# A change to a kernel

A Trainium2 kernel in Tile. Each change is traced through the code before it is run; then its result is given, and at the end why.

## The inputs

From the reference program:

~~~python
D_MODEL = 1024
BATCH = 1
SEQ = 256
DEPTH = 2
N_EVEN = (DEPTH + 1) // 2
N_ODD = DEPTH // 2
RMS_EPS = 1e-6
GDN_HEADS = 4
GDN_DK = 128
GDN_DV = 128
GDN_QK_W = GDN_HEADS * GDN_DK
GDN_V_W = GDN_HEADS * GDN_DV
GDN_CONV = 4
GDN_CHUNK = 64
POOL_WINDOWS = (2, 4, 8, 16)
POOL_GROUPS = len(POOL_WINDOWS)
POOL_GROUP_W = 128
POOL_W = POOL_GROUPS * POOL_GROUP_W
EVEN_QKV = 2 * GDN_QK_W + GDN_V_W
EVEN_IN = EVEN_QKV + GDN_V_W + 2 * GDN_HEADS + POOL_W
EVEN_OUT = GDN_V_W + POOL_W
DIL_PATTERNS = ((128, 1), (512, 4), (2048, 16))
ATT_GROUPS = len(DIL_PATTERNS)
ATT_HEADS = 8
ATT_DH = 128
ATT_W = ATT_HEADS * ATT_DH
ODD_IN = ATT_GROUPS * 3 * ATT_W
ATT_BLOCK = 128
D_FF = 2816
FFN_CONV = 3
GRID_W = 64
CTX_LEN = 256
Q_BLOCK = 128
EPS = 1e-6
ROPE_THETA = 10000.0
A_HEADS = 6
A_KV_HEADS = 2
A_GROUP = A_HEADS // A_KV_HEADS
A_HEAD_DIM = 128
A_Q_WIDTH = A_HEADS * A_HEAD_DIM
A_KV_WIDTH = A_KV_HEADS * A_HEAD_DIM
B_GROUPS = 4
B_GROUP_DIM = 64
C_HEADS = 8
C_QK_DIM = 64
def setup_inputs(seed=0):
    out = dict(first_inputs(seed))
    for name, value in second_inputs(seed + 1).items():
        if name != "x":
            out[name + "_2"] = value
    return out
def setup_inputs(seed=0):
    import zlib
    import numpy as np
    out = dict(_drawn_inputs(seed))
    spreads = {}
    factors = {'norm_mix': 4.188,
     'norm_ffn': 3.589,
     'gdn_norm': 7.6,
     'att_q_norm': 8.0,
     'att_k_norm': 8.0,
     'ffn_conv_b': 8.0,
     'c_lambda_q2_2': 8.0,
     'c_lambda_k2_2': 8.0,
     'b_ada_2': 3.149,
     'a_q_gain_2': 8.0,
     'a_k_gain_2': 8.0,
     'b_gain_2': 4.051,
     'w_group_2': 3.149,
     'b_group_2': 8.0,
     'w_router_2': 3.728,
     'b_router_2': 7.594,
     'w_gate_2': 2.824}
    for name, (base, spread) in spreads.items():
        noise = np.random.default_rng([zlib.crc32(name.encode()), seed]).standard_normal(out[name].shape)
        drawn = base * np.exp(spread * noise) if base else spread * noise
        out[name] = jnp.asarray(drawn.astype(out[name].dtype))
    for name, factor in factors.items():
        out[name] = (out[name] * factor).astype(out[name].dtype)
    return out
~~~

## The kernel

This version passes the check below. Parts that the changes do not touch are left out, as marked.

~~~python
import math
from contextlib import ExitStack
import numpy as np
import concourse.bass as bass
import concourse.tile as tile
from concourse import mybir
from concourse._compat import with_exitstack
F32 = mybir.dt.float32
F32R = mybir.dt.float32r
I32 = mybir.dt.int32
AF = mybir.ActivationFunctionType
ALU = mybir.AluOpType
AX = mybir.AxisListType
PSUM = bass.MemoryType.PSUM
DRAM = bass.MemoryType.DRAM
P = 128
D = 1024
KT = 8
T = 256
# ... lines 20 to 25 stand in the diff
LAM_INIT = 0.8 - 0.6 * math.exp(-0.3)
def _vec_layout():
    cols, at = {}, 0
    for name, n in (("c", 8), ("c2", 8), ("cc", 8), ("ada_b", 96), ("b_ada", 96), ("norm_mix", 16),
                    ("norm_ffn", 16), ("final", 8), ("gconv", 48), ("gdn_norm", 1), ("pool_scale", 4),
                    ("aq", 1), ("ak", 1), ("fconv", 132), ("fconvb", 44), ("a_q2", 1), ("a_k2", 1),
                    ("head_gain", 1), ("lam", 4), ("alog", 4), ("dtb", 4), ("rbias", 40)):
        cols[name] = (at, at + n)
        at += n
    return cols, at
VEC, NVEC = _vec_layout()
_CONSTS = (("ident", 128), ("triu", 128), ("striu", 128), ("iota", 128), ("iota4", 4), ("iota16", 16),
# ... lines 38 to 43 left out
    out, at = {}, 0
# ... lines 45 to 48 left out
def _rope_consts(dim):
# ... lines 50 to 68 left out
    return np.kron(np.eye(n, dtype=np.float32), rot).T.copy(), np.tile(cos, (n, 1)), np.tile(sin, (n, 1))
def _constants():
    i = np.arange(P)
    c = {
        "ident": np.eye(P),
# ... lines 74 to 83 left out
        same = (i[:, None] // (2 * b)) == (i[None, :] // (2 * b))
# ... lines 85 to 90 left out
    for qb, nk, name in ((0, 128, "rel0"), (1, 256, "rel1")):
        r = np.zeros((P, 3, nk), np.float32)
        qi = qb * P + i[:, None]
# ... lines 94 to 113 left out
def _chunks(w, kt, cw):
    k, n = w.shape
    nk, nc = k // (P * kt), n // cw
    a = w.reshape(nk, kt, P, nc, cw).transpose(3, 0, 2, 1, 4)
    return np.ascontiguousarray(a).reshape(nc * nk, P, kt * cw)
def _fm(v):
    return v.reshape(-1, P).T
def prepare(inputs):
# ... lines 122 to 154 left out
    qk = np.ascontiguousarray(w[:, :, :2].transpose(0, 3, 2, 1, 4)).reshape(D, 8 * 768)
    out["od_qk"] = _chunks(qk, KT, 256)
# ... lines 157 to 163 left out
    out["o2_q"] = _chunks(np.ascontiguousarray(w[:, :1024]), KT, 256)
    out["o2_k"] = _chunks(np.ascontiguousarray(w[:, 1024:2048]), KT, 256)
    out["o2_v"] = _chunks(np.ascontiguousarray(w[:, 2048:]), KT, 256)
    out["o2_out"] = _chunks(x["w_out_odd_2"][0], KT, 256)
    for l in range(2):
# ... lines 169 to 171 left out
        for n, kt, nk, cw in (("w_gate_2", 4, 2, 512), ("w_up_2", 4, 2, 512), ("w_down_2", 2, 2, 1024)):
            a = x[n][l].reshape(NE, nk, kt, P, cw).transpose(0, 1, 3, 2, 4).reshape(NE, nk, P, kt * cw)
            parts.append(a)
# ... lines 175 to 177 left out
def kernel_body(ctx: ExitStack, tc: tile.TileContext, a: dict, out: bass.AP, dbg: dict):
    nc = tc.nc
    s_, g_, t_ = nc.scalar, nc.gpsimd, nc.tensor
# ... lines 181 to 196 left out
    v_ = Fenced(nc.vector)
    q_ = Fenced(nc.sync)
    cp = ctx.enter_context(tc.tile_pool(name="cp", bufs=1))
    sm = ctx.enter_context(tc.tile_pool(name="sm", bufs=4))
# ... lines 201 to 203 left out
    def nm(s):
        uid[0] += 1
        return f"{s}_{uid[0]}"
    def psum(tag="acc"):
        return ps.tile([P, 512], F32, tag=tag, name=nm(tag), bufs={"acc": 2, "sc": 2, "tr": 4}[tag])
# ... lines 209 to 214 left out
    C = {k: kb[:, s:e] for k, (s, e) in lay.items()}
    vec = cp.tile([P, NVEC], F32, name="vec")
    nc.sync.dma_start(vec, a["vecs"])
    V = {k: vec[:, s:e] for k, (s, e) in VEC.items()}
    ident = C["ident"]
# ... lines 220 to 230 left out
    W = {"raw": ctx.enter_context(tc.tile_pool(name="wr", bufs=4)),
         "hi": ctx.enter_context(tc.tile_pool(name="wh", bufs=3))}
# ... lines 233 to 236 left out
        raw = W[pool].tile([P, 2048], F32, tag="raw", name=nm("raw"))
# ... lines 238 to 240 left out
        raw, e = re
        hi = W[pool].tile([P, 2048], F32R, tag="hi", name=nm("hi"))
# ... lines 243 to 249 left out
        def add(self, *srcs):
            self.seq += srcs
# ... lines 252 to 262 left out
    ws_ = Stream()
    fetch = ws_.get
    def split_small(pool, name, src, n):
        raw = pool.tile([P, n], F32, name=nm(name))
        nc.sync.dma_start(raw, src)
        hi = pool.tile([P, n], F32R, name=nm(name + "h"))
        lo = pool.tile([P, n], F32R, name=nm(name + "l"))
        s_.copy(hi, raw)
        v_.tensor_tensor(lo, raw, hi.bitcast(F32), op=ALU.subtract)
        return hi, lo
    def mm3(o, lh, ll, rh, rl, first, last):
        t_.matmul(o, lh, rh, start=first, stop=False)
        t_.matmul(o, lh, rl, start=False, stop=False)
        t_.matmul(o, ll, rh, start=False, stop=last)
    def block_fm(o, wh, wl, b, cw, kt, xh, xl, k0=0, first=True, last=True,
                 order=None):
        wh3 = wh.rearrange("p (k c) -> p k c", c=cw)
        wl3 = wl.rearrange("p (k c) -> p k c", c=cw)
        for i, k in enumerate(order or range(kt)):
            mm3(o, wh3[:, k, b * P:(b + 1) * P], wl3[:, k, b * P:(b + 1) * P], xh[:, k0 + k, :], xl[:, k0 + k, :],
                first and i == 0, last and i == kt - 1)
# ... lines 284 to 290 left out
    class Ada:
# ... lines 292 to 305 left out
        def flush(self):
            for i, sl in self.pending:
                v_.tensor_tensor(self.mods[i][:, sl], self.mods[i][:, sl], self.bias[:, sl], op=ALU.add)
            self.pending = []
        def step(self):
# ... lines 311 to 317 left out
            for b in range(2):
                m = 2 * self.at + b
                w = raw[:, b, :]
                for i in act:
                    col = self.mods[i][:, m:m + 1]
                    if i == 0:
                        o = w if len(act) == 1 else W["ada1"].tile([P, D], F32, tag="junk", name=nm("junk"))
                        v_.scalar_tensor_tensor(o, w, 1.0, self.rows[i], op0=ALU.mult, op1=ALU.mult, accum_out=col)
                    else:
                        g_.tensor_tensor(w, w, self.rows[i], op=ALU.mult)
                        s_.activation(w, w, AF.Copy, accum_out=col)
            self.flush()
            if self.at % 4 == 3:
                self.pending = [(i, slice(self.at // 4 * 8, self.at // 4 * 8 + 8)) for i in act]
# ... lines 332 to 336 left out
    def pump(n=1):
        for _ in range(n):
# ... lines 339 to 342 left out
    def pump_until(i, at=24):
        while adas[i].at < at:
# ... lines 345 to 347 left out
    class Side:
        width = 1
        def __init__(self):
            self.gens, self.turn = [], 0
        def add(self, g):
            self.gens.append(g)
        def tick(self, n=1):
            for _ in range(n):
                if not self.gens:
                    return
                self.turn += 1
                g = self.gens[self.turn % min(self.width, len(self.gens))]
                if next(g, self) is self:
                    self.gens.remove(g)
        def drain(self):
            while self.gens:
                self.tick()
    side = Side()
    def mod(i, which, c):
        return adas[i].mods[which][:, c * 8:(c + 1) * 8]
    def one_plus(sc, gain=None):
        t = cp.tile([P, KT], F32, name=nm("mA"))
        if gain is None:
            v_.tensor_scalar(t, sc, 1.0, None, op0=ALU.add)
        else:
            v_.scalar_tensor_tensor(t, sc, 1.0, gain, op0=ALU.add, op1=ALU.mult)
        return t
    def rsqrt(src, n, scale, eps):
        vv = sm.tile([P, 16], F32, tag="rs_v", name=nm("rsv"))[:, :n]
        hh = sm.tile([P, 16], F32, tag="rs_h", name=nm("rsh"))[:, :n]
        yi = sm.tile([P, 16], I32, tag="rs_y", name=nm("rsy"), bufs=8)[:, :n]
        tt = sm.tile([P, 16], F32, tag="rs_t", name=nm("rst"))[:, :n]
        pp = sm.tile([P, 16], F32, tag="rs_p", name=nm("rsp"))[:, :n]
        v_.tensor_scalar(vv, src, scale, eps, op0=ALU.mult, op1=ALU.add)
        v_.tensor_scalar(yi, vv.bitcast(I32), -0.5, float(0x5F3759DF), op0=ALU.mult, op1=ALU.add)
        v_.tensor_scalar(hh, vv, -0.5, None, op0=ALU.mult)
        y = yi.bitcast(F32)
        v_.tensor_tensor(tt, y, y, op=ALU.mult)
        v_.tensor_tensor(tt, tt, hh, op=ALU.mult)
        v_.scalar_tensor_tensor(y, tt, 1.5, y, op0=ALU.add, op1=ALU.mult)
        v_.tensor_tensor(tt, y, y, op=ALU.mult)
        v_.tensor_tensor(tt, tt, vv, op=ALU.mult)
        v_.tensor_scalar(pp, tt, 0.375, -1.25, op0=ALU.mult, op1=ALU.add)
        v_.tensor_tensor(tt, tt, pp, op=ALU.mult)
# ... lines 392 to 394 left out
    nq = ctx.enter_context(tc.tile_pool(name="nq", bufs=3))
    class Norm:
# ... lines 397 to 409 left out
        def finish(self):
            y = rsqrt(self.st[:, 0:2], 2, 1.0 / D, 1e-6)
            self.row = psum("tr")
            for tb in range(2):
                bcast_cols(self.row[:, tb * P:(tb + 1) * P], y[:, tb:tb + 1])
            return self
    def norm_f32(nrm, A, B, h):
        row = nrm.finish().row
        for k in range(KT):
            v_.scalar_tensor_tensor(h[:, k, :], nrm.x[:, k, :], A[:, k:k + 1], row[:, :T], op0=ALU.mult, op1=ALU.mult)
            s_.activation(h[:, k, :], h[:, k, :], AF.Identity, bias=B[:, k:k + 1])
    def norm_mod(nrm, A, B, hh, hl):
        row = nrm.finish().row
        tmps = {}
        for k in range(KT + 1):
            if k < KT:
                tmps[k] = nq.tile([P, T], F32, tag="ntmp", name=nm("ntmp"))
                v_.scalar_tensor_tensor(tmps[k], nrm.x[:, k, :], A[:, k:k + 1], row[:, :T], op0=ALU.mult, op1=ALU.mult)
                s_.activation(hh[:, k, :], tmps[k], AF.Identity, bias=B[:, k:k + 1])
            if k > 0:
                v_.scalar_tensor_tensor(hl[:, k - 1, :], tmps.pop(k - 1), B[:, k - 1:k], hh[:, k - 1, :].bitcast(F32),
                                        op0=ALU.add, op1=ALU.subtract)
    def hilo(hi, lo, src):
        s_.copy(hi, src)
        v_.tensor_tensor(lo, src, hi.bitcast(F32), op=ALU.subtract)
    def proj_add(cat_h, cat_l, streams, each=None, order=None):
        nt = cat_h.shape[-1]
        for j in range(4):
            wh, wl = fetch()
            for b in range(2):
                o = psum("sc" if b else "acc")
                block_fm(o[:, :nt], wh, wl, b, 256, KT, cat_h, cat_l, order=order)
                m = 2 * j + b
                for x, g, t0, nrm in streams:
                    v_.scalar_tensor_tensor(x[:, m, :], o[:, t0:t0 + T], g[:, m:m + 1], x[:, m, :], op0=ALU.mult,
# ... lines 445 to 448 left out
    ws_.add(*[a["ev_in"][j] for j in range(10)], *[a["ev_out"][j] for j in range(4)])
    def add_ffn(l):
        ws_.add(*[a[f"up{l}"][j] for j in range(22)], *[a[f"down{l}"][j] for j in range(16)])
    add_ffn(0)
    for h in range(8):
        ws_.add(*[a["od_qk"][3 * h + j] for j in range(3)], *[a["od_v"][2 * h + j] for j in range(2)])
    ws_.add(*[a["od_out"][j] for j in range(4)])
    add_ffn(1)
    ws_.add(a["e2_qk"][0], a["e2_vf"][0], a["e2_qk"][1], a["e2_qk"][2], a["e2_vf"][1], a["e2_qk"][3],
            *[a["e2_out"][j] for j in range(4)])
    dyn = {}
    def add_moe(l, n_static):
        n = NE + n_static
        def src(j, i):
            return a[f"moe{l}"][j, i] if j < NE else (lambda: dyn[(l, j - NE)](i))
        for j in range(n + 1):
            if j < n:
                ws_.add(*[src(j, i) for i in range(4)])
            if j > 0:
                ws_.add(*[src(j - 1, i) for i in range(4, 6)])
# ... lines 469 to 476 stand in the diff
        print("ADA", tag, [q.at for q in adas])
    first_norm = Norm(xT).all().finish()
    bst = ExitStack()
    bap = bst.enter_context(tc.tile_pool(name="bap", bufs=1, side="right"))
    bah, bal = split_small(bap, "ba", a["ev_ba"], 64)
    pump_until(0, 8)
    pw = bap.tile([P, 4, P], F32, name="pw")
    nc.scalar.dma_start(pw.rearrange("p g c -> p (g c)"), a["pool_w"])
    with ExitStack() as st:
        eo = st.enter_context(tc.tile_pool(name="eo", bufs=1))
# ... lines 487 to 490 left out
        ep = st3.enter_context(tc.tile_pool(name="ep", bufs=1))
        hh = ep.tile([P, KT, T], F32R, name="e_hh")
        hl = ep.tile([P, KT, T], F32R, name="e_hl")
        A = one_plus(mod(0, 0, 1), V["norm_mix"][:, 0:8])
        norm_mod(first_norm, A, mod(0, 0, 0), hh, hl)
# ... lines 496 to 505 left out
        def gates():
            o = psum("sc")
            for k in range(KT):
                mm3(o[:8, :T], bah[:, k * 8:(k + 1) * 8], bal[:, k * 8:(k + 1) * 8], hh[:, k, :], hl[:, k, :], k == 0,
                    k == KT - 1)
            baF = ep.tile([8, T], F32, name="baF")
            s_.copy(baF, o[:8, :T])
            pt = psum("tr")
            for tb in range(2):
                t_.transpose(pt[:, tb * 8:tb * 8 + 8], baF[:, tb * P:(tb + 1) * P], ident[:8, :8])
            yield
            ba = ep.tile([P, 2, 8], F32, name="ba")
            v_.tensor_copy(ba.rearrange("p a b -> p (a b)"), pt[:, :16])
            s_.activation(beta, ba[:, :, 0:4], AF.Exp, scale=-1.0)
# ... lines 520 to 523 left out
            s_.activation(sp, sp, AF.Exp, scale=-1.0)
            s_.activation(sp, sp, AF.Ln, bias=1.0)
            ea = ep.tile([P, 4], F32, name="ea")
            s_.activation(ea, V["alog"], AF.Exp)
            yield
            v_.tensor_scalar(beta, beta, 1.0, None, op0=ALU.add)
            v_.reciprocal(beta, beta)
# ... lines 531 to 537 left out
            yield
            v_.tensor_copy(gc.rearrange("p a b -> p (a b)"), pt[:, :12])
            v_.tensor_tensor(kd, gc[:, 2, :], gc[:, 0, :], op=ALU.subtract)
            s_.activation(kd, kd, AF.Exp)
            s_.activation(neg1, gc[:, 1, :], AF.Exp)
            yield
            v_.tensor_scalar(neg1, neg1, -1.0, None, op0=ALU.mult)
        def pooling():
            prev = pf
            for lv in range(4):
# ... lines 548 to 554 left out
                g_.tensor_tensor(pf[:, lv, :], mean, pf[:, lv, :], op=ALU.subtract)
# ... lines 556 to 559 left out
        def w2k(name, tag, bufs=1):
# ... lines 561 to 565 left out
        def mm4(lhs, rhs, tag="sc"):
# ... lines 567 to 570 left out
        def tr4(src):
            o = psum("tr")
            for h in range(4):
                t_.transpose(o[:, h * P:(h + 1) * P], src(h), ident)
            return o
        def gdn():
            y = rsqrt(stq[:, 0:16], 16, 1.0, 1e-6)
            yq = sm.tile([P, 16], F32, name=nm("yq"))
            v_.tensor_scalar(yq[:, 0:8], y[:, 0:8], GDN_SCALE, None, op0=ALU.mult)
            v_.tensor_copy(yq[:, 8:16], y[:, 8:16])
            for m in range(4, 12, 2):
# ... lines 582 to 585 left out
                yield
# ... lines 587 to 589 left out
            for n in range(2):
                tsl = slice(n * P, (n + 1) * P)
# ... lines 592 to 597 left out
                kk = mm4(lambda h: qkv[:, 4 + h, tsl], lambda h: qkv[:, 4 + h, tsl])
                qk = mm4(lambda h: qkv[:, 4 + h, tsl], lambda h: qkv[:, h, tsl])
                yield
                for h in range(4):
                    v_.tensor_scalar(DT[:, h, :], row[:, h * P:(h + 1) * P], gc[:, n, h:h + 1], 0.0, op0=ALU.subtract,
                                     op1=ALU.min)
                if n == 1:
                    s_.activation(flat(eg), row, AF.Exp)
                s_.activation(DT, DT, AF.Exp)
                yield
# ... lines 608 to 610 left out
                v_.tensor_tensor(IT[:, n], blocks(qk), DT, op=ALU.mult)
            R = [w2k("R", f"R{n}") for n in range(2)]
            Tm = [w2k("T", f"T{n}") for n in range(2)]
            def masked(lv, n):
                X = w2k("X", f"X{n}", 2)
                g_.tensor_tensor(X, LT[:, n], masks[:, lv:lv + 1, :].to_broadcast([P, 4, P]), op=ALU.mult)
                return X
            Xn = [masked(0, n) for n in range(2)]
            yield
            for n in range(2):
                v_.scalar_tensor_tensor(R[n], Xn[n], -1.0, ident[:, None, :].to_broadcast([P, 4, P]), op0=ALU.mult,
                                        op1=ALU.add)
                s_.copy(flat(Tm[n]), tr4(lambda h: R[n][:, h, :]))
            Xn = [masked(1, n) for n in range(2)]
            yield
            for lv in range(1, 7):
                X = Xn
# ... lines 628 to 630 left out
                for n in range(2):
                    py = mm4(lambda h: X[n][:, h, :], lambda h: Tm[n][:, h, :], "tr")
                    Y.append(w2k("Y", f"Y{n}"))
                    s_.copy(flat(Y[n]), py)
                yield
# ... lines 636 to 642 left out
            def vt(n, h):
# ... lines 644 to 677 left out
        for j in range(10):
            wh, wl = fetch()
# ... lines 680 to 711 left out
        ep = st.enter_context(tc.tile_pool(name="ez", bufs=1))
        cath = ep.tile([P, KT, T], F32R, name="e_cath")
        catl = ep.tile([P, KT, T], F32R, name="e_catl")
# ... lines 715 to 721 left out
        for g in range(0, 4, 2):
# ... lines 723 to 725 left out
            for i in range(2):
                sc, oi = V["pool_scale"][:, g + i:g + i + 1], o[:, i * T:(i + 1) * T]
# ... lines 728 to 741 left out
        proj_add(cath, catl, [(xT, mod(0, 0, 2), 0, nrm)], each=lambda j: pump(j % 2))
# ... lines 743 to 746 left out
    def ffn(l, nrm, ups, downs, each=None):
        with ExitStack() as st:
            fp = st.enter_context(tc.tile_pool(name=f"fp{l}", bufs=1))
            ah = fp.tile([P, 22, T], F32R, name=f"f_ah{l}")
            al = fp.tile([P, 22, T], F32R, name=f"f_al{l}")
            hh = fp.tile([P, KT, T], F32R, name=f"f_hh{l}")
            hl = fp.tile([P, KT, T], F32R, name=f"f_hl{l}")
# ... lines 754 to 757 left out
            for j in range(22):
                wh, wl = fetch()
# ... lines 760 to 767 left out
                s_.activation(gt, og[:, :T], AF.Identity, scale=cw[:, b0 + 44 + j:b0 + 45 + j],
                              bias=cb[:, l * 22 + j:l * 22 + j + 1])
# ... lines 770 to 775 left out
                at = fp.tile([P, T], F32, tag="at", name=nm("at"), bufs=2)
# ... lines 777 to 781 left out
            for m in range(8):
                o = psum()
                for half in range(2):
                    wh, wl = fetch()
# ... lines 786 to 794 left out
    with ExitStack() as st:
        op_ = st.enter_context(tc.tile_pool(name="odp", bufs=1))
        K = load_consts(op_, "k_att", _ACONSTS)
        hh = op_.tile([P, KT, T], F32R, name="d_hh")
        hl = op_.tile([P, KT, T], F32R, name="d_hl")
        cath = op_.tile([P, KT, T], F32R, name="d_cath")
        catl = op_.tile([P, KT, T], F32R, name="d_catl")
# ... lines 802 to 806 left out
        def attend(h, qk, vv, stp):
# ... lines 808 to 817 left out
            def scores(qb):
                nk = (qb + 1) * P
                sps = [psum("sc"), psum("sc") if qb else None]
                out = []
                for g in range(3):
                    i, j = (0, g) if qb == 0 else divmod(g, 2)
                    o = sps[i][:, j * nk:(j + 1) * nk]
                    t_.matmul(o, qk[:, g, qb * P:(qb + 1) * P], qk[:, 3 + g, :nk], start=True, stop=True)
                    out.append(o)
                return out
            def soft(qb, sps):
                nk = (qb + 1) * P
                sc = op_.tile([P, 3, T], F32, tag="s_sc", name=nm("sc"), bufs=2)[:, :, :nk]
                for g in range(3):
                    v_.scalar_tensor_tensor(sc[:, g, :], sps[g], rq[:, g * 2 + qb:g * 2 + qb + 1], rel[qb][:, g, :],
                                            op0=ALU.mult, op1=ALU.add)
                mx = sm.tile([P, 1], F32, tag="mx", name=nm("mx"))
                v_.tensor_reduce(mx, sc, AX.XY, ALU.max)
                v_.tensor_scalar(mx, mx, -slope, None, op0=ALU.mult)
                pe = op_.tile([P, 3, T], F32, tag="s_pe", name=nm("pe"), bufs=2)[:, :, :nk]
                ls = sm.tile([P, 1], F32, tag="ls", name=nm("ls"))
                s_.activation(pe, sc, AF.Exp, scale=slope, bias=mx, accum_out=ls)
                return pe, ls
            def turn(qb, pe, ls):
                v_.reciprocal(ls, ls)
                v_.tensor_scalar(pe, pe, ls, None, op0=ALU.mult)
                pT = op_.tile([P, 6, P], F32, tag="s_pT", name=nm("pT"), bufs=2)
                for i0 in range(0, 3 * (qb + 1), 3):
                    tr = psum("tr")
                    for i in range(i0, i0 + 3):
                        g, kb_ = divmod(i, qb + 1)
                        t_.transpose(tr[:, (i - i0) * P:(i - i0 + 1) * P], pe[:, g, kb_ * P:(kb_ + 1) * P], ident)
                    s_.copy(pT[:, i0:i0 + 3, :].rearrange("p a b -> p (a b)"), tr[:, :3 * P])
                return pT
            def values(qb, pT):
                oT = psum("tr")
                nblk = 3 * (qb + 1)
                for i in range(nblk):
                    g, kb_ = divmod(i, qb + 1)
                    t_.matmul(oT[:, :P], vv[:, kb_, g, :], pT[:, i, :], start=(i == 0), stop=(i == nblk - 1))
                return oT
# ... lines 859 to 861 left out
            s0 = scores(0)
            yield
            p0 = soft(0, s0)
            yield
            s1 = scores(1)
            t0 = turn(0, *p0)
            yield
            p1 = soft(1, s1)
            o0 = values(0, t0)
            yield
            t1 = turn(1, *p1)
# ... lines 873 to 877 left out
        for h in range(8):
            qk = op_.tile([P, 6, T], F32, tag="qk", name=nm("qk"), bufs=2)
            vv = op_.tile([P, 2, 3, P], F32, tag="vv", name=nm("vv"), bufs=2)
            stp = psum("tr")
            for j in range(3):
                wh, wl = fetch()
# ... lines 884 to 896 left out
            for i in range(2):
                wh, wl = fetch()
                w3h = wh.rearrange("p (k c) -> p k c", c=384)
                w3l = wl.rearrange("p (k c) -> p k c", c=384)
                for tb in range(2):
                    for k in range(4):
                        kt = i * 4 + k
                        tsl = slice(tb * P, (tb + 1) * P)
# ... lines 905 to 909 left out
            side.drain()
            side.add(attend(h, qk, vv, stp))
        side.drain()
# ... lines 913 to 919 left out
    hp = cst.enter_context(tc.tile_pool(name="e2x", bufs=1, side="right"))
# ... lines 921 to 927 left out
    with ExitStack() as st:
        qp = st.enter_context(tc.tile_pool(name="e2p", bufs=1))
        cat = qp.tile([P, KT, 2 * T], F32, name="q_cat")
        hp = cst.enter_context(tc.tile_pool(name="e2h", bufs=1, side="right"))
# ... lines 932 to 934 left out
        hp = st2.enter_context(tc.tile_pool(name="e2k", bufs=1))
# ... lines 936 to 941 left out
        vt = hp.tile([P, 4, 256], F32, name="q_v")
        gf = cat[:, 6:8, :].rearrange("p m (b c) -> p m b c", b=4)
        def w2k(name):
            return hp.tile([P, 2 * T], F32, tag="w2k", name=nm(name), bufs=4)
# ... lines 946 to 963 left out
            u = hp.tile([P, T], F32, tag="ru", name=nm("ru"), bufs=2)
# ... lines 965 to 967 left out
        def keys(b, o):
            hg = cat[:, 6 + b, :]
# ... lines 970 to 1007 left out
        def query(h, o):
            hg = cat[:, h, :]
# ... lines 1010 to 1017 left out
        def unit(h, hg, rq, blocks):
            kv, n = h // 3, len(blocks)
            sp_ = psum("sc")
            nk = blocks[0][2]
            for i, (tb, k0, _) in enumerate(blocks):
                t_.matmul(sp_[:, i * nk:(i + 1) * nk], hg[:, tb * P:(tb + 1) * P], kk[:, kv, k0:k0 + nk], start=True,
                          stop=True)
            yield
            pe = w2k("pe")
            mx = sm.tile([P, 2], F32, tag="mx2", name=nm("mx"))
            ls = sm.tile([P, 2], F32, tag="ls2", name=nm("ls"))
            tb0 = blocks[0][0]
            v_.tensor_reduce(mx[:, :n], sp_.rearrange("p (n k) -> p n k", n=n), AX.X, ALU.max)
            v_.scalar_tensor_tensor(mx[:, :n], mx[:, :n], -1.0, rq[:, tb0:tb0 + n], op0=ALU.mult, op1=ALU.mult)
            for i in range(n):
                s_.activation(pe[:, i * nk:(i + 1) * nk], sp_[:, i * nk:(i + 1) * nk], AF.Exp,
                              scale=rq[:, tb0 + i:tb0 + i + 1], bias=mx[:, i:i + 1], accum_out=ls[:, i:i + 1])
            yield
            v_.reciprocal(ls[:, :n], ls[:, :n])
            for i in range(n):
                v_.tensor_scalar(pe[:, i * nk:(i + 1) * nk], pe[:, i * nk:(i + 1) * nk], ls[:, i:i + 1], None,
                                 op0=ALU.mult)
            tr = psum("tr")
            for i in range(4):
                t_.transpose(tr[:, i * P:(i + 1) * P], pe[:, i * P:(i + 1) * P], ident)
            pT = hp.tile([P, 4, P], F32, tag="pT", name=nm("pT"), bufs=4)
            s_.copy(pT.rearrange("p a b -> p (a b)"), tr)
            yield
            oT = psum("tr")
            nkb = nk // P
            for i, (tb, k0, _) in enumerate(blocks):
                for kb_ in range(nkb):
                    t_.matmul(oT[:, i * P:(i + 1) * P], vt[:, k0 // P + kb_, kv * P:(kv + 1) * P], pT[:, i * nkb + kb_, :],
                              start=(kb_ == 0), stop=(kb_ == nkb - 1))
            s_.copy(cat[:, h, tb0 * P:(tb0 + n) * P], oT[:, :n * P])
        def tok_proj(evac):
            wh, wl = fetch()
            w3h = wh.rearrange("p (k c) -> p k c", c=256)
            w3l = wl.rearrange("p (k c) -> p k c", c=256)
            for tb in (2, 3, 0, 1):
                xh, xl = (hhc, hlc) if tb > 1 else (hhl, hll)
                o = psum()
                tsl = slice(tb % 2 * P, (tb % 2 + 1) * P)
# ... lines 1061 to 1064 left out
        side.width = 4
        wh, wl = fetch()
# ... lines 1067 to 1072 left out
        for j in range(3):
            wh, wl = fetch()
# ... lines 1075 to 1085 left out
        qp = cst.enter_context(tc.tile_pool(name="e2c", bufs=1, side="right"))
        cath = qp.tile([P, KT, 2 * T], F32R, name="q_cath")
        catl = qp.tile([P, KT, 2 * T], F32R, name="q_catl")
        side.drain()
# ... lines 1090 to 1104 left out
    def moe(l, streams):
# ... lines 1106 to 1123 left out
        with ExitStack() as rs:
# ... lines 1125 to 1128 left out
            for i, (nrm, A, B, g) in enumerate(streams):
# ... lines 1130 to 1136 left out
                for tb in range(2):
# ... lines 1138 to 1143 left out
                    r0 = i * T + tb * P
# ... lines 1145 to 1258 left out
            for c in range(1, TB):
# ... lines 1260 to 1262 left out
                tt(ok, ok, nov, ALU.subtract)
# ... lines 1264 to 1269 left out
            for j in range(NV):
                pick = rp.tile([P, 4, nov_n], F32, tag="pick", name=nm("pick"), bufs=2)
                v_.scalar_tensor_tensor(pick, pos3, float(j), tab3, op0=ALU.is_equal, op1=ALU.mult)
                v_.tensor_reduce(otab[:, :, j], pick, AX.X, ALU.add)
# ... lines 1274 to 1277 left out
        wk = xs_.enter_context(tc.tile_pool(name=f"wk{l}", bufs=1))
# ... lines 1279 to 1282 left out
        def transpose_in(xg):
            xh = wk.tile([P, KT, P], F32R, tag="xh", name=nm("xh"), bufs=2)
            xl = wk.tile([P, KT, P], F32R, tag="xl", name=nm("xl"), bufs=2)
            for k4 in range(0, KT, 4):
                tr = psum("tr")
                for k in range(k4, k4 + 4):
                    t_.transpose(tr[:, (k - k4) * P:(k - k4 + 1) * P], xg[:, k * P:(k + 1) * P], ident)
                sl = slice(k4, k4 + 4)
                hilo(xh[:, sl, :].rearrange("p a b -> p (a b)"), xl[:, sl, :].rearrange("p a b -> p (a b)"), tr)
            return xh, xl
        def up_proj(xin, get):
            o = psum()
            for i in range(2):
                w = get()
                w3h = w[0].rearrange("p (k c) -> p k c", c=512)
                w3l = w[1].rearrange("p (k c) -> p k c", c=512)
                for k in range(4):
                    kt = 4 * i + k
                    mm3(o, xin[0][:, kt, :], xin[1][:, kt, :], w3h[:, k, :], w3l[:, k, :], kt == 0, kt == 7)
# ... lines 1302 to 1307 left out
        def act_t(sg):
            tr = psum("tr")
            for k in range(4):
                t_.transpose(tr[:, k * P:(k + 1) * P], sg[:, k * P:(k + 1) * P], ident)
            ah = wk.tile([P, 4, P], F32R, tag="ah", name=nm("ah"), bufs=2)
            al = wk.tile([P, 4, P], F32R, tag="al", name=nm("al"), bufs=2)
            hilo(ah.rearrange("p a b -> p (a b)"), al.rearrange("p a b -> p (a b)"), tr)
            return ah, al
        def down_proj(act, get, gcol, scol):
            ob = wk.tile([P, D], F32, tag="ob", name=nm("ob"), bufs=2)
            po = [psum("sc"), psum("sc")]
            for i in range(2):
                w = get()
                w3h = w[0].rearrange("p (k c) -> p k c", c=1024)
                w3l = w[1].rearrange("p (k c) -> p k c", c=1024)
                for half in range(2):
                    c0 = half * 512
                    for k in range(2):
                        kt = 2 * i + k
                        mm3(po[half], act[0][:, kt, :], act[1][:, kt, :], w3h[:, k, c0:c0 + 512],
                            w3l[:, k, c0:c0 + 512], kt == 0, kt == 3)
            for half in range(2):
                s_.activation(ob[:, half * 512:(half + 1) * 512], po[half], AF.Copy, scale=gcol)
# ... lines 1331 to 1335 left out
        tiles = [dict(g=idx[:, 0, e:e + 1], s=idx[:, 1, e:e + 1], w=gate[:, e:e + 1]) for e in range(NE)]
        for j in range(n_static):
            tiles.append(dict(g=oidx[:, 0, j:j + 1], s=oidx[:, 1, j:j + 1], w=ogate[:, j:j + 1]))
# ... lines 1339 to 1343 left out
        for j in range(n + 1):
            t = tiles[j] if j < n else None
            p = tiles[j - 1] if j > 0 else None
            if t is not None:
                pg = up_proj(t["xin"], fetch)
            if p is not None:
                p["act"] = act_t(p["sg"])
            if t is not None:
                pu = up_proj(t["xin"], fetch)
# ... lines 1353 to 1357 left out
            if p is not None:
                down_proj(p["act"], fetch, p["w"], p["s"])
        W["loop"] = xs_.enter_context(tc.tile_pool(name=f"lp{l}", bufs=1))
# ... lines 1361 to 1376 left out
        xs_.close()
        wk = ms.enter_context(tc.tile_pool(name=f"yk{l}", bufs=1))
        yys = []
        for b in range(TB):
            yys.append(wk.tile([P, 2, D], F32, name=nm("yy")))
# ... lines 1382 to 1387 left out
        for i, (nrm, A, B, g) in enumerate(streams):
            x = nrm.x
            new = Norm(x)
            for k2 in range(0, KT, 2):
                o = psum("sc" if k2 % 4 else "acc").rearrange("p (a b t) -> p a b t", a=2, b=2)
                for k in range(2):
                    for tb in range(2):
                        t_.transpose(o[:, k, tb, :], yys[2 * i + tb][:, 0, (k2 + k) * P:(k2 + k + 1) * P], ident)
# ... lines 1396 to 1398 left out
                                            x[:, kk_, :], op0=ALU.mult, op1=ALU.add)
                    new.feed(kk_)
            out_norms.append(new)
        ms.close()
        return out_norms
    nrmx, nrmc = moe(0, [(nrmx, one_plus(mod(2, 0, 4)), mod(2, 0, 3), mod(2, 0, 5)),
                      (nrmc, one_plus(mod(2, 1, 4)), mod(2, 1, 3), mod(2, 1, 5))])
    dump("x_moe0", xT.rearrange("p k t -> p (k t)"))
    dump("c_moe0", ctxT.rearrange("p k t -> p (k t)"))
# ... lines 1408 to 1492 stand in the diff
            v_.tensor_scalar(sq, sq, -2.0 ** 60, None, op0=ALU.max)
            v_.tensor_tensor(sq, sq, sq, op=ALU.mult)
            v_.tensor_reduce(ssq, sq, AX.X, ALU.add)
            fin = sm.tile([P, 2], F32, tag="fin", name=nm("fin"))
            v_.tensor_scalar(fin, ssq, 2.0 ** 64, 2.0 ** -32, op0=ALU.is_lt, op1=ALU.mult)
# ... lines 1498 to 1541 stand in the diff
    for k in range(KT):
        v_.scalar_tensor_tensor(xT[:, k, :], xT[:, k, :], V["final"][:, k:k + 1], row[:, :T], op0=ALU.mult,
                                op1=ALU.mult)
        if k % 2:
            nc.sync.dma_start(out[:, (k - 1) * T:(k + 1) * T], xT[:, k - 1:k + 1, :].rearrange("p k t -> p (k t)"))
GDN_SCALE = 128.0 ** -0.5
def build(arrays, dbg_shapes=None):
    import concourse.bacc as _bacc
    import concourse.tile as _tile
    nc = _bacc.Bacc("TRN2", target_bir_lowering=False, num_devices=1)
# ... lines 1552 to 1565 left out
~~~

## The check

Each version is built for the chip and then run in the instruction-level simulator with its race detector on. The run must end, and the outputs must be finite and agree with the reference within bounds. A version can fail by a data race, a semaphore race, a deadlock, NaN or inf, wrong values, a read of memory that it has not written, or a refusal by the build. The simulator fills memory that was never written with NaN and refuses most reads of bytes that still belong to an earlier tile. Tile gives a tile its slot at its first write; tiles of one tag take their slots in the order in which the code first writes them, while other ready work may be reordered; a deadlock over slots is found when the kernel is built.

## Change 1, to the kernel above

~~~diff
--- before.py
+++ after.py
@@ -20,6 +20,10 @@
 NE = 16
 FENCE = 0
 LATER = 50
+O2 = (("q", 0), ("k", 0), ("q", 1), ("k", 1), ("v", 0), ("q", 2), ("k", 2), ("v", 1), ("q", 3), ("k", 3), ("v", 2),
+      ("v", 3))
+O2T = (2, 3)
+PT3 = 4
 EXTRA = 1
 E2P = (1, 1, 1, 3)
 BIG = 1.0e30
@@ -469,8 +473,8 @@
     STATIC = (3, 2)
     add_moe(0, STATIC[0])
     ws_.stop()
-    for j in range(4):
-        ws_.add(a["o2_q"][j], a["o2_k"][j], a["o2_v"][j])
+    for what, j in O2:
+        ws_.add(a["o2_" + what][j])
     ws_.add(*[a["o2_out"][j] for j in range(4)])
     add_moe(1, STATIC[1])
     def where(tag):
@@ -1408,85 +1412,80 @@
     with ExitStack() as st:
         dp = st.enter_context(tc.tile_pool(name="o2k", bufs=1))
         K = load_consts(dp, "k_odd", _OCONSTS)
-        cath = dp.tile([P, KT, T], F32R, name="o_cath")
-        catl = dp.tile([P, KT, T], F32R, name="o_catl")
         hst = ExitStack()
         hp = hst.enter_context(tc.tile_pool(name="o2h", bufs=1, side="right"))
         hh = hp.tile([P, KT, 2 * T], F32R, name="o_hh")
         hl = hp.tile([P, KT, 2 * T], F32R, name="o_hl")
         norm_mod(nrmx, one_plus(mod(3, 0, 1)), mod(3, 0, 0), hh[:, :, :T], hl[:, :, :T])
         norm_mod(nrmc, one_plus(mod(3, 1, 1)), mod(3, 1, 0), hh[:, :, T:], hl[:, :, T:])
-        lam2 = dp.tile([P, 2], F32, name="lam2")
+        small = dp.tile([P, 6], F32, name="small")
+        lam2, el, nlam, hg = small[:, 0:2], small[:, 2:4], small[:, 4:5], small[:, 5:6]
         lv = V["lam"].rearrange("p (a b) -> p a b", b=2)
         v_.tensor_tensor(lam2, lv[:, :, 0], lv[:, :, 1], op=ALU.mult)
         pt = psum("tr")
         t_.matmul(pt[:, 0:2], ones, lam2, start=True, stop=True)
-        el = dp.tile([P, 2], F32, name="el")
         s_.activation(el, pt[:, 0:2], AF.Exp)
-        nlam = dp.tile([P, 1], F32, name="nlam")
         v_.scalar_tensor_tensor(nlam, el[:, 1:2], LAM_INIT, el[:, 0:1], op0=ALU.subtract, op1=ALU.subtract)
-        hg = sm.tile([P, 1], F32, name="hg")
         v_.tensor_scalar(hg, V["head_gain"], 1.0 - LAM_INIT, None, op0=ALU.mult)
         vt = dp.tile([P, 4, D], F32, name="o_v")
-        def attend(h, qk):
+        qks = dp.tile([P, 8, 3 * T], F32, name="o_qk")
+        done = [0] * 8
+        turns = [0]
+        def attend(h):
+            qk = qks[:, h, :]
             pr = psum("tr")
             t_.matmul(pr, K["rot_c"], qk[:, :2 * T], start=True, stop=True)
             yield
             two = qk[:, :2 * T].rearrange("p (a b) -> p a b", a=2)
-            u = dp.tile([P, 2, T], F32, tag="ru", name=nm("ru"), bufs=1)
+            u = dp.tile([P, 2 * T], F32, tag="pe0", name=nm("ru"), bufs=3)
+            u = u.rearrange("p (a b) -> p a b", a=2)
             v_.tensor_tensor(u, pr.rearrange("p (a b) -> p a b", a=2), K["sin_c"][:, None, :].to_broadcast([P, 2, T]),
                              op=ALU.mult)
             v_.tensor_tensor(two, two, K["cos_c"][:, None, :].to_broadcast([P, 2, T]), op=ALU.mult)
             v_.tensor_tensor(two, two, u, op=ALU.add)
-            def scores(qb):
-                out = []
-                for m in range(2):
-                    sp_ = psum("sc")
-                    r0 = 64 * m
-                    t_.matmul(sp_, qk[r0:r0 + 64, qb * P:(qb + 1) * P], qk[r0:r0 + 64, T:], start=True, stop=True)
-                    out.append(sp_)
-                return out
-            def soft(sps):
-                mx = sm.tile([P, 2], F32, tag="mx2", name=nm("mx"))
-                ls = sm.tile([P, 2], F32, tag="ls2", name=nm("ls"))
-                pes = [dp.tile([P, 512], F32, tag=f"pe{m}", name=nm("pe"), bufs=2) for m in range(2)]
-                for m in range(2):
-                    v_.tensor_reduce(mx[:, m:m + 1], sps[m], AX.X, ALU.max)
-                v_.tensor_scalar(mx, mx, -0.125, None, op0=ALU.mult)
-                for m in range(2):
-                    s_.activation(pes[m], sps[m], AF.Exp, scale=0.125, bias=mx[:, m:m + 1], accum_out=ls[:, m:m + 1])
-                return pes, ls
-            def turn(pes, ls):
-                v_.reciprocal(ls, ls)
-                v_.tensor_tensor(ls[:, 1:2], ls[:, 1:2], nlam, op=ALU.mult)
-                v_.tensor_scalar(pes[0], pes[0], ls[:, 0:1], None, op0=ALU.mult)
-                v_.scalar_tensor_tensor(pes[0], pes[1], ls[:, 1:2], pes[0], op0=ALU.mult, op1=ALU.add)
-                tr = psum("tr")
-                for kb_ in range(4):
-                    t_.transpose(tr[:, kb_ * P:(kb_ + 1) * P], pes[0][:, kb_ * P:(kb_ + 1) * P], ident)
-                pT = dp.tile([P, 4, P], F32, tag="pT3", name=nm("pT"), bufs=2)
-                s_.copy(pT.rearrange("p a b -> p (a b)"), tr)
-                return pT
-            oS = dp.tile([P, 2, P], F32, tag="oS", name=nm("oS"), bufs=2)
-            def values(qb, pT):
-                o = psum("tr")
-                for kb_ in range(4):
-                    t_.matmul(o[:, :P], pT[:, kb_, :], vt[:, kb_, h * P:(h + 1) * P], start=(kb_ == 0),
-                              stop=(kb_ == 3))
-                s_.copy(oS[:, qb, :], o[:, :P])
-            s0 = scores(0)
-            yield
-            p0 = soft(s0)
-            s1 = scores(1)
-            yield
-            t0 = turn(*p0)
-            p1 = soft(s1)
-            yield
-            values(0, t0)
-            t1 = turn(*p1)
-            yield
-            values(1, t1)
-            yield
+            oS = dp.tile([P, 2, P], F32, tag="oS", name=nm("oS"), bufs=3)
+            for qb in range(2):
+                side.add(unit(h, qb, qk, oS))
+        def unit(h, qb, qk, oS):
+            while not ready[min(h // 2, 2)]:
+                yield
+            turns[0] += 1
+            sps = []
+            for m in range(2):
+                sp_ = psum(("sc", "tr")[turns[0] % 2])
+                r0 = 64 * m
+                t_.matmul(sp_, qk[r0:r0 + 64, qb * P:(qb + 1) * P], qk[r0:r0 + 64, T:], start=True, stop=True)
+                sps.append(sp_)
+            yield
+            mx = sm.tile([P, 2], F32, tag="mx2", name=nm("mx"))
+            ls = sm.tile([P, 2], F32, tag="ls2", name=nm("ls"))
+            pes = [dp.tile([P, 512], F32, tag=f"pe{m}", name=nm("pe"), bufs=3 - m) for m in range(2)]
+            for m in range(2):
+                v_.tensor_reduce(mx[:, m:m + 1], sps[m], AX.X, ALU.max)
+            v_.tensor_scalar(mx, mx, -0.125, None, op0=ALU.mult)
+            for m in range(2):
+                s_.activation(pes[m], sps[m], AF.Exp, scale=0.125, bias=mx[:, m:m + 1], accum_out=ls[:, m:m + 1])
+            yield
+            v_.reciprocal(ls, ls)
+            v_.tensor_tensor(ls[:, 1:2], ls[:, 1:2], nlam, op=ALU.mult)
+            v_.tensor_scalar(pes[0], pes[0], ls[:, 0:1], None, op0=ALU.mult)
+            v_.scalar_tensor_tensor(pes[0], pes[1], ls[:, 1:2], pes[0], op0=ALU.mult, op1=ALU.add)
+            tr = psum("tr")
+            for kb_ in range(4):
+                t_.transpose(tr[:, kb_ * P:(kb_ + 1) * P], pes[0][:, kb_ * P:(kb_ + 1) * P], ident)
+            pT = dp.tile([P, 4, P], F32, tag="pT3", name=nm("pT"), bufs=PT3)
+            s_.copy(pT.rearrange("p a b -> p (a b)"), tr)
+            yield
+            while not ready[h // 2]:
+                yield
+            o = psum("tr")
+            for kb_ in range(4):
+                t_.matmul(o[:, :P], pT[:, kb_, :], vt[:, kb_, h * P:(h + 1) * P], start=(kb_ == 0), stop=(kb_ == 3))
+            s_.copy(oS[:, qb, :], o[:, :P])
+            done[h] += 1
+            if done[h] == 2:
+                side.add(finish(h, qk, oS))
+        def finish(h, qk, oS):
             sq = dp.tile([P, 2, P], F32, tag="osq", name=nm("osq"), bufs=1)
             ssq = sm.tile([P, 2], F32, tag="ssq", name=nm("ssq"))
             v_.tensor_scalar(sq, oS, 2.0 ** -32, 2.0 ** 60, op0=ALU.mult, op1=ALU.min)
@@ -1498,44 +1497,48 @@
             v_.tensor_scalar(ssq, ssq, 2.0 ** 64, None, op0=ALU.min)
             y = rsqrt(ssq, 2, 1.0 / P, 1e-6 * 2.0 ** -64)
             v_.tensor_tensor(fin, y, fin, op=ALU.mult)
+            yield
             o = psum("tr")
             for qb in range(2):
                 v_.tensor_scalar(oS[:, qb, :], oS[:, qb, :], fin[:, qb:qb + 1], None, op0=ALU.mult)
                 t_.transpose(o[:, qb * P:(qb + 1) * P], oS[:, qb, :], ident)
-            s_.activation(cath[:, h, :], o[:, :T], AF.Copy, scale=hg)
-            yield
-            v_.scalar_tensor_tensor(catl[:, h, :], o[:, :T], hg, cath[:, h, :].bitcast(F32), op0=ALU.mult,
-                                    op1=ALU.subtract)
-        side.width = 2
-        for j in range(4):
-            qks = [dp.tile([P, 3 * T], F32, tag="qk", name=nm("qk"), bufs=4) for _ in range(2)]
-            for part in range(2):
-                wh, wl = fetch()
-                for b in range(2):
+            s_.activation(qk[:, :T], o[:, :T], AF.Copy, scale=hg)
+        side.width = 4
+        ready = [False] * 4
+        for what, j in O2:
+            wh, wl = fetch()
+            if what == "v":
+                w3h = wh.rearrange("p (k c) -> p k c", c=256)
+                w3l = wl.rearrange("p (k c) -> p k c", c=256)
+                for tb in range(4):
                     o = psum()
-                    if part == 0:
-                        block_fm(o[:, :T], wh, wl, b, 256, KT, hh[:, :, :T], hl[:, :, :T])
-                        s_.copy(qks[b][:, :T], o[:, :T])
-                    else:
-                        block_fm(o, wh, wl, b, 256, KT, hh, hl)
-                        s_.copy(qks[b][:, T:], o)
-                    side.tick(2)
+                    tsl = slice(tb * P, (tb + 1) * P)
+                    for kt in range(KT):
+                        mm3(o[:, :256], hh[:, kt, tsl], hl[:, kt, tsl], w3h[:, kt, :], w3l[:, kt, :], kt == 0, kt == 7)
+                    s_.copy(vt[:, tb, j * 256:(j + 1) * 256], o[:, :256])
+                    side.tick(O2T[0])
+                ready[j] = True
+                continue
             for b in range(2):
-                side.add(attend(2 * j + b, qks[b]))
-            wh, wl = fetch()
-            w3h = wh.rearrange("p (k c) -> p k c", c=256)
-            w3l = wl.rearrange("p (k c) -> p k c", c=256)
-            for tb in range(4):
                 o = psum()
-                tsl = slice(tb * P, (tb + 1) * P)
-                for kt in range(KT):
-                    mm3(o[:, :256], hh[:, kt, tsl], hl[:, kt, tsl], w3h[:, kt, :], w3l[:, kt, :], kt == 0, kt == 7)
-                s_.copy(vt[:, tb, j * 256:(j + 1) * 256], o[:, :256])
-                side.tick(1)
+                if what == "q":
+                    block_fm(o[:, :T], wh, wl, b, 256, KT, hh[:, :, :T], hl[:, :, :T])
+                    s_.copy(qks[:, 2 * j + b, :T], o[:, :T])
+                else:
+                    block_fm(o, wh, wl, b, 256, KT, hh, hl)
+                    s_.copy(qks[:, 2 * j + b, T:], o)
+                    side.add(attend(2 * j + b))
+                side.tick(O2T[1])
         hst.close()
+        hp = hst.enter_context(tc.tile_pool(name="o2c", bufs=1, side="right"))
+        cath = hp.tile([P, KT, T], F32R, name="o_cath")
+        catl = hp.tile([P, KT, T], F32R, name="o_catl")
         side.drain()
+        for h in range(8):
+            hilo(cath[:, h, :], catl[:, h, :], qks[:, h, :T])
         nrm = Norm(xT)
         proj_add(cath, catl, [(xT, mod(3, 0, 2), 0, nrm)])
+        hst.close()
     dump("x_mix3", xT.rearrange("p k t -> p (k t)"))
     nrm, = moe(1, [(nrm, one_plus(mod(3, 0, 4)), mod(3, 0, 3), mod(3, 0, 5))])
     row = nrm.finish().row
~~~

### Trace

1. Hunks in diff order.
 - Constants `O2` (12 entries), `O2T = (2, 3)` and `PT3 = 4`.
 - The weight stream of this layer follows `O2` instead of q, k, v per j.
 - `o_cath`/`o_catl` leave pool `o2k`. `lam2, el, nlam, hg` become columns of one `[P, 6]` tile. `o_qk` `[P, 8, 768]` replaces tag `qk`.
 - `attend` does only the rotation, with `u` under tag `pe0` (bufs 3), and then queues two `unit` generators.
 - `unit` has scores in `sc` or `tr`, then softmax, transposes and values. Tags are `pe0` (3), `pe1` (2), `pT3` (4) and `oS` (3).
 - `finish` yields before its transposes and writes `qk[:, :T]`.
 - The main loop uses width 4, and `ready` gates the units. `o2c` holds cath/catl, filled by `hilo` after `side.drain()`.

2. Weight order. `for what, j in O2: ws_.add(...)` and `for what, j in O2: wh, wl = fetch()` walk the same tuple. It names q, k and v 0..3 once each, so 12 fetches meet 12 adds and `o2_out` follows as before. For every j, q precedes k, and `attend(2j+b)` is added only after `s_.copy(qks[:, 2*j+b, T:], o)`. Both parts of the head are therefore written before the rotation matmul reads them.

3. Small tile. `lam2` is written by VectorE before the matmul, `el` by ScalarE from `pt`, `nlam` from `el`, and `hg` from `V["head_gain"]`. These are disjoint columns, each written before its first read. `scale=hg` is a `[P, 1]` pointer, which ScalarE takes. Legal.

4. Value columns. Head h reads `vt[:, kb_, h*P:(h+1)*P]`. Piece j = h // 2 covers columns 256j to 256j+255, and `ready[j]` is set after all four `tb` copies are traced. `while not ready[h // 2]: yield` precedes the read. For h = 7, piece 3 covers 768..1023 and the read is 896..1023. No unwritten byte is read.

5. Can spinning units hang the trace? `tick(n)` is bounded, and `ready` is set by the main loop, which never waits on `side`. By `drain`, all four flags are True. Each `next` then advances a generator, so the loop ends.

6. Is `qk[:, :T]` overwritten too early? `finish` is added only at `done[h] == 2`, after both units traced their score matmuls. `hilo` reads after the drain. Reads precede the overwrite in program order, and Tile tracks that dependence.

7. Slots of `oS`, bufs 3: `finish` goes to the end of the list, so can many heads hold a tile? The list by hand, with `turn` taken as 0 at the start:
 - k0: `attend(0)` takes two ticks, then its units spin. `attend(1)` finishes during q1. The list is [u00, u01, u10, u11], all spinning through v0; a2 and a3 wait behind.
 - q2/k2, 12 ticks: each of the four does scores, softmax and turn.
 - v1: u11 writes oS(1), u00 writes oS(0), then u10 and u01 complete them, and f1 and f0 are queued. Live: 2.
 - q3 to v2: f1 ends in q3 and f0 in v2, before u30 writes oS(3). Live: 1.
 - Drain: u20 makes oS(2) live, u41 makes oS(4) live. Live {3, 2, 4} = 3. f3 ends before u51 opens oS(5): {4, 2, 5}. f4 ends before u61 opens oS(6): {2, 5, 6}. f2 ends before u71 opens oS(7): {5, 6, 7}.
 The maximum is 3, equal to bufs. The starting `turn` comes from earlier work and could shift this by one. One extra live tile leaves a values bank waiting, but a `finish` needs only one `tr` bank of four and does not depend on that copy.

8. Slots of `tr` (4), `sc` (2), `pe0` and `pe1`. `gens[turn % min(width, len)]` touches only the first four entries, and removals shift left, so at most four generators are part-way. First wave: u11 scores in `tr`, u00 in `sc`, u01 in `tr`, u10 in `sc`. All four `tr` banks are held by u11 and u01, and u10's banks wait for u00's.
 - u11's softmax takes pe0#1 and pe1#1 and frees two `tr`; u00's frees `sc` for u10.
 - u01 takes pe0#3, but pe1#3 waits. `scalar_tensor_tensor` of u11's turn releases pe1#1 and needs no PSUM, so it opens.
 - u10 needs pe0#4, beyond 3. It waits for u11's transposes, whose bank comes from those u11 freed. No circle.
 Worst case: two `tr` units before softmax hold four banks, and the other two generators hold at most two `pe0`. The third `pe0` lets one softmax run and frees two banks. `u` under `pe0` is written and read in one step from an already written `pr`. Closed.

9. `pT3`, bufs 4: it is held from turn to values, perhaps while spinning. At most four units are part-way, so at most four are live. `ls2` is held from softmax to turn by at most four units in a pool of 4; `fin` in `finish` likewise.

10. Score banks. Partitions 0..63 and 64..127 use different row groups, and the Trainium skill's PSUM page says different row tiles must not access one bank together. Each m has its own `psum(...)` tile of a full bank, so the two never share one.

11. `o2c` reuses the right side after `hst.close()`. The projections reading `hh`/`hl` are all traced before, and the first write there is `hilo` after the drain. An `ExitStack` may be re-entered after close. 16 KiB sits where 32 KiB sat. Before, `cath` was the rounded scaled value and `catl` the remainder; now the scaled value is kept in F32 and split the same way, so the numbers agree.

12. Space in `o2k` per partition. Removed: cath/catl 16384, qk 12288, ru 2048, pe 8192, pT3 4096, oS 2048, or 45056. Added: o_qk 24576, pe 10240, pT3 8192, oS 3072, or 46080. Growth is 1024 bytes, less some padding of the merged small tiles. The full total cannot be formed because constants and several pools are in left-out lines, though the large pools visibly run near the limit.

13. Names. `unit`, `vt` and `hg` are rebound in the kernel function. The earlier layer's generators were drained before, so none sees the new binding.

14. Weighing. No fault is met on the printed lines. The riskiest access is the `oS` copy with three slots while `finish` queues at the end, closed by the list count and by `finish` needing nothing from that copy. The remaining doubt is the unseen space total. The forecast is that the version passes.

Verdict before the run: it passes the check (chance of passing: 77 in 100).

### Result

The version passed the check.

## Why change 1 passed

A near version deadlocked:

~~~text
DeadlockException: Deadlock detected!
Tile pT_2585_16008 (needed by I-16009, InstTensorCopy from kernel.py::1476) is waiting for a slot of tag 'pT3' of pool 'o2k' (bufs=2); all of that tag's slots are held by pT_2559_15844, pT_2582_15971.
Tile hi_2840_17397 (needed by I-17399, InstTensorCopy from kernel.py::247) is waiting for a slot of tag 'hi' of pool 'wh' (bufs=3); all of that tag's slots are held by hi_2688_16632, hi_2713_16802, hi_2833_17331.
Tile raw_2934_17927 (needed by I-17928, InstDMACopy from kernel.py::190) is waiting for a slot of tag 'raw' of pool 'wr' (bufs=4); all of that tag's slots are held by raw_2839_17395, raw_2846_17461, raw_2853_17527, raw_2931_17909.
[cut]
~~~

From that version to this one:

~~~diff
--- before.py
+++ after.py
@@ -24,4 +24,5 @@
       ("v", 3))
 O2T = (2, 3)
+PT3 = 4
 EXTRA = 1
 E2P = (1, 1, 1, 3)
@@ -1418,14 +1419,12 @@
         norm_mod(nrmx, one_plus(mod(3, 0, 1)), mod(3, 0, 0), hh[:, :, :T], hl[:, :, :T])
         norm_mod(nrmc, one_plus(mod(3, 1, 1)), mod(3, 1, 0), hh[:, :, T:], hl[:, :, T:])
-        lam2 = dp.tile([P, 2], F32, name="lam2")
+        small = dp.tile([P, 6], F32, name="small")
+        lam2, el, nlam, hg = small[:, 0:2], small[:, 2:4], small[:, 4:5], small[:, 5:6]
         lv = V["lam"].rearrange("p (a b) -> p a b", b=2)
         v_.tensor_tensor(lam2, lv[:, :, 0], lv[:, :, 1], op=ALU.mult)
         pt = psum("tr")
         t_.matmul(pt[:, 0:2], ones, lam2, start=True, stop=True)
-        el = dp.tile([P, 2], F32, name="el")
         s_.activation(el, pt[:, 0:2], AF.Exp)
-        nlam = dp.tile([P, 1], F32, name="nlam")
         v_.scalar_tensor_tensor(nlam, el[:, 1:2], LAM_INIT, el[:, 0:1], op0=ALU.subtract, op1=ALU.subtract)
-        hg = sm.tile([P, 1], F32, name="hg")
         v_.tensor_scalar(hg, V["head_gain"], 1.0 - LAM_INIT, None, op0=ALU.mult)
         vt = dp.tile([P, 4, D], F32, name="o_v")
@@ -1449,4 +1448,6 @@
                 side.add(unit(h, qb, qk, oS))
         def unit(h, qb, qk, oS):
+            while not ready[min(h // 2, 2)]:
+                yield
             turns[0] += 1
             sps = []
@@ -1473,5 +1474,5 @@
             for kb_ in range(4):
                 t_.transpose(tr[:, kb_ * P:(kb_ + 1) * P], pes[0][:, kb_ * P:(kb_ + 1) * P], ident)
-            pT = dp.tile([P, 4, P], F32, tag="pT3", name=nm("pT"), bufs=2)
+            pT = dp.tile([P, 4, P], F32, tag="pT3", name=nm("pT"), bufs=PT3)
             s_.copy(pT.rearrange("p a b -> p (a b)"), tr)
             yield
~~~

The place that could break most easily is tag `pT3`: a unit writes `pT` and then may spin at `while not ready[h // 2]: yield` before the values that free the slot.

`g = self.gens[self.turn % min(self.width, len(self.gens))]` with `side.width = 4` advances only the first four generators. At most four units are therefore part-way, and `bufs=PT3` gives four slots.

The entry gate `while not ready[min(h // 2, 2)]` also makes heads 0 to 5 start only when their piece of `vt` is traced. Only heads 6 and 7 can spin while holding `pT`.

The near version had `bufs=2` and no entry gate. Units could finish their transposes before `v` 0 was fetched, and the message shows the result: a third `pT` waits while two others hold the slots. Those two are freed only by value matmuls. Tags `hi` and `raw` of the weight stream are stuck too. How these waits join into one circle is not shown, since the message is cut.

The rule is that a slot must be freeable without work that waits behind the blocked first write. It comes from the message and the stated slot order. The two edits were made together, along with the merging of the small tiles, so which alone suffices is not run.

On a chip. No chip run of this version is shown, and a pass in the simulator leaves that open.

The trace in hindsight. The forecast was right. Step 9 decided it, with step 8's bound of four part-way generators against four slots.

Step 9 did not credit the entry gate, and step 14 ranked `oS` as the riskiest place, while the near run broke at `pT3`. Recounted from a starting turn of 0, step 7's list holds, with a maximum of three `oS` tiles; four `pT` are live after k2, which equals `PT3`.

Step 7's "could shift this by one" was a guess, and step 12's "visibly run near the limit" rested on left-out pools. Step 13's `hg` is not shown to be rebound: on the printed lines the earlier `hg` is a local of `keys` and `query` and a parameter of `unit`. The growth of 1024 bytes before padding recounts. The pass settles the space doubt and shows that the real starting turn builds without deadlock.

To carry over. When interleaved generators hold a tile while waiting for a later streamed weight, count how many can hold that tag at once against its bufs, and check whether a gate keeps them from starting before that weight is traced.
